# A change to a kernel

A Trainium2 kernel in Tile. Each change is traced through the code before it is run; then its result is given, and at the end why.

## The inputs

From the reference program:

~~~python
D_MODEL = 1024
BATCH = 1
SEQ = 2048
DEPTH = 1
ATTN_HEADS = 8
ATTN_KV_HEADS = 2
HEAD_DIM = 64
ATTN_GROUP = ATTN_HEADS // ATTN_KV_HEADS
ATTN_WIDTH = ATTN_HEADS * HEAD_DIM
KV_WIDTH = ATTN_KV_HEADS * HEAD_DIM
ROT_DIM = HEAD_DIM // 4
ROPE_THETA = 500000.0
IDX_HEADS = 4
IDX_DIM = 64
TOPK_MAX = 256
Q_BLOCK = 128
SSM_HEADS = 16
SSM_HEAD_DIM = 64
SSM_WIDTH = SSM_HEADS * SSM_HEAD_DIM
SSM_GROUPS = 4
SSM_HEADS_PER_GROUP = SSM_HEADS // SSM_GROUPS
SSM_STATE = 64
CONV_K = 4
CHUNK = 128
CONV_WIDTH = SSM_WIDTH + 2 * SSM_GROUPS * SSM_STATE
N_BRANCH = 2
EPS = 1e-6
SPLIT_SIZES = (ATTN_WIDTH, KV_WIDTH, KV_WIDTH, ATTN_WIDTH,
               IDX_HEADS * IDX_DIM, IDX_DIM, IDX_HEADS,
               SSM_WIDTH, SSM_WIDTH, SSM_GROUPS * SSM_STATE, SSM_GROUPS * SSM_STATE, SSM_HEADS,
               N_BRANCH * D_MODEL)
IN_WIDTH = sum(SPLIT_SIZES)
SPLIT_OFFSETS = tuple(int(o) for o in np.cumsum(SPLIT_SIZES)[:-1])
_drawn_inputs = setup_inputs
def setup_inputs(seed: int = 0) -> dict:
    key = jax.random.key(seed)
    ks = jax.random.split(key, 16)
    f32 = jnp.float32
    x = jax.random.normal(ks[0], (BATCH, SEQ, D_MODEL), f32)
    offset = jax.random.randint(ks[1], (BATCH, 1), 0, 4096, dtype=jnp.int32)
    positions = jnp.arange(SEQ, dtype=jnp.int32)[None, :] + offset
    norm_w = 1.0 + 0.02 * jax.random.normal(ks[2], (DEPTH, D_MODEL), f32)
    w_in = jax.random.normal(ks[3], (DEPTH, D_MODEL, IN_WIDTH), f32) * D_MODEL ** -0.5
    gate_bias = 0.01 * jax.random.normal(ks[4], (DEPTH, N_BRANCH * D_MODEL), f32)
    conv_w = jax.random.normal(ks[5], (DEPTH, CONV_K, CONV_WIDTH), f32) * CONV_K ** -0.5
    conv_b = 0.01 * jax.random.normal(ks[6], (DEPTH, CONV_WIDTH), f32)
    u = jax.random.uniform(ks[7], (DEPTH, SSM_HEADS), f32)
    dt0 = jnp.exp(u * (jnp.log(0.1) - jnp.log(0.001)) + jnp.log(0.001))
    dt_bias = dt0 + jnp.log(-jnp.expm1(-dt0))
    a_log = jnp.log(jax.random.uniform(ks[8], (DEPTH, SSM_HEADS), f32, 1.0, 16.0))
    d_skip = 1.0 + 0.1 * jax.random.normal(ks[9], (DEPTH, SSM_HEADS), f32)
    ssm_norm_w = 1.0 + 0.02 * jax.random.normal(ks[10], (DEPTH, SSM_WIDTH), f32)
    w_branch_a = jax.random.normal(ks[11], (DEPTH, ATTN_WIDTH, D_MODEL), f32) * ATTN_WIDTH ** -0.5
    w_branch_b = jax.random.normal(ks[12], (DEPTH, SSM_WIDTH, D_MODEL), f32) * SSM_WIDTH ** -0.5
    w_out = jax.random.normal(ks[13], (DEPTH, D_MODEL, D_MODEL), f32) * D_MODEL ** -0.5
    final_norm_w = 1.0 + 0.02 * jax.random.normal(ks[14], (D_MODEL,), f32)
    return {"x": x, "positions": positions, "norm_w": norm_w, "w_in": w_in, "gate_bias": gate_bias,
            "conv_w": conv_w, "conv_b": conv_b, "dt_bias": dt_bias, "a_log": a_log, "d_skip": d_skip,
            "ssm_norm_w": ssm_norm_w, "w_branch_a": w_branch_a, "w_branch_b": w_branch_b,
            "w_out": w_out, "final_norm_w": final_norm_w}
def setup_inputs(seed=0):
    import zlib
    import numpy as np
    out = dict(_drawn_inputs(seed))
    spreads = {}
    factors = {'norm_w': 3.604,
     'gate_bias': 27.472,
     'conv_b': 26.036,
     'ssm_norm_w': 94.564,
     'final_norm_w': 23.659,
     'd_skip': 27.241}
    for name, (base, spread) in spreads.items():
        noise = np.random.default_rng([zlib.crc32(name.encode()), seed]).standard_normal(out[name].shape)
        drawn = base * np.exp(spread * noise) if base else spread * noise
        out[name] = __import__('jax').numpy.asarray(drawn.astype(out[name].dtype))
    for name, factor in factors.items():
        out[name] = (out[name] * factor).astype(out[name].dtype)
    return out
~~~

## The kernel

This version passes the check below. Parts that the changes do not touch are left out, as marked.

~~~python
import math
from contextlib import ExitStack
import numpy as _np
import concourse.bass as bass
import concourse.tile as tile
from concourse import mybir
from concourse.masks import make_identity
FT = mybir.dt.float32
F16 = mybir.dt.float16
BF = mybir.dt.bfloat16
I32 = mybir.dt.int32
U8 = mybir.dt.uint8
I8 = mybir.dt.int8
AF = mybir.ActivationFunctionType
OP = mybir.AluOpType
AX = mybir.AxisListType
PSUM = bass.MemoryType.PSUM
DRAM = bass.MemoryType.DRAM
P = 128
S = 2048
D = 1024
NT = S // P
KC = D // P
H = 8
G = 2
HD = 64
IH = 4
NH = 16
# ... lines 29 to 32 left out
C_ZB, C_XB, C_BB, C_CB, C_DT, C_GT = 1604, 2628, 3652, 3908, 4164, 4180
TINY = 2.0 ** -126
BIG = 3.0e38
def MARK(label):
    pass
def _chain(*gens):
    for g in gens:
        yield from g
def _run_all(gen):
    while True:
        try:
            next(gen)
        except StopIteration as e:
            return e.value
def _take(gen, n):
    for _ in range(n):
# ... lines 49 to 62 left out
def _zip(a, b, na, nb):
    ia = ib = 0
    la = lb = True
    while la or lb:
        if la and (not lb or ia * nb <= ib * na):
            try:
                w = next(a)
                ia += 1
                yield w
            except StopIteration:
                la = False
        elif lb:
            try:
                w = next(b)
                ib += 1
                yield w
            except StopIteration:
                lb = False
def interleave(main, sides):
    total = max(1e-9, main[1])
    done, pos = 0.0, [0.0] * len(sides)
    for w in main[0]:
        done += w
        for k, (gen, ln) in enumerate(sides):
            while pos[k] is not None and pos[k] < ln * done / total:
                try:
                    pos[k] += next(gen)
                except StopIteration:
                    pos[k] = None
    for k, (gen, ln) in enumerate(sides):
        if pos[k] is not None:
            for _ in gen:
                pass
# ... lines 96 to 104 left out
XG = (0,), (1,), (2, 3)
SQE = "AVAA"
SPE = "PAAA"
TRE = "VA", "VA", "VA", "VA"
GB0 = 0
ORD = 'x0', 'p', 'b', 'x1', 'x2', 'x3', 'x'
# ... lines 111 to 131 stand in the diff
T_CNT = 4.5
F_FIN = 1.0
def hybrid_block(ctx, tc, a, out, dbg=None):
    nc = tc.nc
    V, A, PL, PE, SP = nc.vector, nc.scalar, nc.gpsimd, nc.tensor, nc.sync
    def pool(name, bufs, **kw):
        return ctx.enter_context(tc.tile_pool(name=name, bufs=bufs, **kw))
    x_d = a["x"][0]
    w_d = a["w_in"][0]
    cst = pool("cst", 1)
    dram = pool("dram", 1, space=DRAM)
    sm = pool("sm", 4)
    xctx = ExitStack()
    xp = xctx.enter_context(tc.tile_pool(name="xp", bufs=1))
    wpA = xctx.enter_context(tc.tile_pool(name="wpA", bufs=1))
    sctx = ExitStack()
    wsA = sctx.enter_context(tc.tile_pool(name="wsA", bufs=1))
    xsctx = ExitStack()
    xs = xsctx.enter_context(tc.tile_pool(name="xs", bufs=1))
    psc = ExitStack()
    psA = psc.enter_context(tc.tile_pool(name="psA", bufs=3, space=PSUM))
    psT = psc.enter_context(tc.tile_pool(name="psT", bufs=3, space=PSUM))
    psL = psc.enter_context(tc.tile_pool(name="psL", bufs=2, space=PSUM))
    def accps(shape, dt=FT):
        return psA.tile(shape, dt, name="acc", tag="acc")
    def trps(shape, dt=FT):
        return psT.tile(shape, dt, name="trp", tag="trp")
    def lgps0(shape, dt=FT):
        return psL.tile(shape, dt, name="lgp", tag="lgp")
    lgps = lgps0
    used = []
    wsc = cst.tile([P, 2 * 32], I32, name="wsc")
    wns = cst.tile([P, 32, KC], FT, name="wns")
    def pow2(f2, name):
        t = sm.tile([P, 1], I32, name=name + "t", tag="p2t")
        k = len(used)
        used.append(name)
# ... lines 169 to 183 left out
        for _ in range(3):
# ... lines 185 to 188 left out
    def weights_g(src, n, kc, name, stage, wp, wtag, junk=None):
# ... lines 190 to 198 left out
        ac = sm.tile([P, 1], FT, name=name + "a", tag="wac")
        A.activation(lo if junk is None else junk[0], st, AF.Square, accum_out=ac)
# ... lines 201 to 205 left out
        PE.matmul(pf, mxn, ac, start=True, stop=True)
# ... lines 207 to 246 left out
    id16 = cst.tile([P, P], F16, name="id16")
# ... lines 248 to 254 left out
    PL.affine_select(triu, triu, pattern=[[1, P]], compare_op=OP.is_ge, fill=0.0, base=0, channel_multiplier=-1)
# ... lines 256 to 267 left out
    mxs = mx[:, 1:2]
# ... lines 269 to 287 left out
        for _ in range(4):
# ... lines 289 to 301 left out
    def xstart():
# ... lines 303 to 305 left out
        def sq(k, o):
# ... lines 307 to 357 left out
        A.activation(th, xt, AF.Square, accum_out=ss)
        V.tensor_scalar(ss, ss, 2.0 ** -20 / D, EPS * 2.0 ** -20, OP.mult, OP.add)
        rs = rsqrt(ss, 1, "xr", p0)
        A.activation(th, xt, AF.Copy, scale=rs)
# ... lines 362 to 365 left out
    def proj(ps, i, hi, lo, first=True, last=True):
# ... lines 367 to 394 left out
    def dt_steps(b, pd):
# ... lines 396 to 413 left out
        A.activation(e, e, AF.Exp, scale=-1.0)
# ... lines 415 to 429 left out
        PE.matmul(pc, triu, fl(da), start=True, stop=True)
        V.tensor_copy(fl(acm[:, bs]), pc)
        pt_ = trps([P, N])
        PE.matmul(pt_, ones, fl(da), start=True, stop=True)
# ... lines 434 to 437 left out
        pv = pt_.rearrange("p (i j r) -> p i j r", j=NH // 2, r=2)
# ... lines 439 to 459 left out
    def conv(ps, m, cws, mi, cp, dst):
# ... lines 461 to 464 left out
        ac = cp.tile([P, 512], FT, name="cac", tag="cac")
# ... lines 466 to 471 left out
    def projT(ps, b, hi, lo, m, t0=0, t1=512):
# ... lines 473 to 490 left out
    X = {0}
    def load_i(c0, n, key, wp, tag, ws):
        MARK("ssdW")
        hi, lo, _, _ = yield from weights_g(w_d[:, c0:c0 + n], n, KC, key, ws, wp, tag)
        W[key] = hi, lo
    def load_dt(ws, wp):
        MARK("dt")
        hi, lo, _, inv = yield from weights_g(w_d[:, C_DT:C_DT + NH], NH, KC, "dt", ws, wp, "wd")
# ... lines 499 to 575 left out
        for hf in range(2):
# ... lines 577 to 579 left out
    def scan(u):
# ... lines 581 to 588 left out
        hs = slice(4 * g, 4 * g + 4)
# ... lines 590 to 639 left out
        def tail():
# ... lines 641 to 645 left out
            for k in range(4):
                MARK("ssdT")
                hl = sp.tile([P, 2, 256], F16, name="ohl")
# ... lines 649 to 682 left out
        while key not in W:
# ... lines 684 to 688 left out
    def idx_tiles(i0, i1, p1):
        for i in range(i0, i1):
# ... lines 691 to 698 left out
            hl = p1.tile([P, 6, 2, HD], F16, name="hl")
# ... lines 700 to 715 left out
    for k, _ in enumerate(xstart()):
# ... lines 717 to 719 left out
    if True:
        ra_ = dict(reuse_waits="tile")
        actx, cctx, ectx = ExitStack(), ExitStack(), ExitStack()
        sp = actx.enter_context(tc.tile_pool(name="sp", bufs=2, **ra_))
        xzp = actx.enter_context(tc.tile_pool(name="xzp", bufs=2, **ra_))
        bcp = actx.enter_context(tc.tile_pool(name="bcp", bufs=2, **ra_))
        cp = cctx.enter_context(tc.tile_pool(name="cp", bufs=2, **ra_))
        p0b = ectx.enter_context(tc.tile_pool(name="p0b", bufs=1, **ra_))
        pd = ectx.enter_context(tc.tile_pool(name="pd", bufs=1, **ra_))
        if True:
            xt_ = lambda *ts: _chain(*(xtile(i, p0b) for i in ts))
            wst = [_chain(load_z(0, wsA), load_x(1, wsA), load_z(1, wsA))]
            def x_stream():
                yield from xt_(4, 5)
                yield from dt_steps(0, pd)
                for b in range(1, 4):
                    yield from xt_(*range(max(6, 4 * b), 4 * b + 4))
                    X.add(b)
                    yield from dt_steps(b, pd)
            xst = x_stream()
            for u in range(-1, 15):
                tm = 20.6 if u % 2 == 0 else 30.8
                sides = []
                if u == -1:
                    sides.append((load_dt(pd, pd), 25))
                else:
                    while ("dt", u // 2 % 4) not in W:
                        next(xst, None)
                    sides.append((scan(u), 11))
                while (u + 1) // 2 % 4 not in X:
                    next(xst, None)
                if u == 9:
                    rope_tables(p0b.tile([P, D], FT, name="xt"))
                if u == 5:
                    wst[0] = _chain(load_bc(1, wsA), load_x(2, wsA), load_z(2, wsA), load_x(3, wsA), load_z(3, wsA))
                    next(wst[0], None)
                if u in (-1, 0, 6, 7, 8):
                    sides.append((_pace(wst[0], tm), tm))
                if u < 6:
                    sides.append((_pace(xst, tm), tm))
                if u == 14:
                    wst[0] = _chain(load_i(C_QI, 256, "iq", wpB, "w2", wsA), load_i(C_QI + 256, NI - 256, "ik", wpA, "w1", wsA))
                    sides.append((_pace(wst[0], tm), tm))
                    gz = projs(15)
                    interleave((_take(gz, 2), 10.2), sides)
# ... lines 765 to 767 left out
                    p1 = actx.enter_context(tc.tile_pool(name="p1a", bufs=2, **ra_))
                    interleave((_chain(gz, idx_tiles(0, NE, p1)), 10.4 + 3.4 * NE), [(scan_last(), SC15)])
                else:
                    interleave((gz if u == -1 else projs(u + 1), tm), sides)
        actx.close()
    psc.close()
    psA = psc.enter_context(tc.tile_pool(name="psA1", bufs=PA_, space=PSUM, reuse_waits="tile"))
    psT = psc.enter_context(tc.tile_pool(name="psT1", bufs=8 - PA_, space=PSUM, reuse_waits="tile"))
# ... lines 776 to 786 stand in the diff
    kk = kx.tile([P, 2, S], F16, name="kk")
    jkS = [kx.tile([P, KC, 256], I8, name="jkS")]
    for i in range(NE):
        load_k(i)
    MARK("topk")
    junkp = kx
    jkV = junkp.tile([P, S], U8, name="jkV")
    jkA = jkS[0].rearrange("p k n -> p (k n)")
    msk = dram.tile([NT, P, S], BF, name="msk")
    tie = junkp.tile([P, S], FT, name="tie")
    PL.iota(tie, pattern=[[1, S]], base=1, channel_multiplier=0, allow_small_or_imprecise_dtypes=True)
    V.tensor_scalar(tie, tie, -TINY, None, OP.mult)
# ... lines 799 to 812 stand in the diff
    cneg = cst.tile([P, 1], FT, name="cneg")
    V.memset(cneg, -(2.0 ** 60))
    nsel = cst.tile([P, NT], FT, name="nsel")
    V.memset(nsel, 0.0)
    bad = cst.tile([P, 1], I32, name="bad")
    qts = {}
    def load_q(i, lp):
        if i not in qts:
            qts[i] = lp.tile([P, IH, P], F16, name="qs", tag="qs")
            SP.dma_start_transpose(qts[i], hix[i, :, 0:IH * P])
        return qts[i]
    def scores(i, sc, lp, s1):
# ... lines 825 to 828 left out
        for c0 in range(0, n, 512):
            c1 = min(n, c0 + 512)
            for h in range(IH):
                ps = lgps([P, 512])
                PE.matmul(ps[:, :c1 - c0], qt[:, h], kk[:, 0, c0:c1], start=True, stop=False)
                PE.matmul(ps[:, :c1 - c0], qt[:, h], kk[:, 1, c0:c1], start=False, stop=True)
                r = lp.tile([P, 512], FT, name="r", tag="r")
                A.activation(r[:, :c1 - c0], ps[:, :c1 - c0], AF.Relu)
                V.scalar_tensor_tensor(sc[:, c0:c1], r[:, :c1 - c0], wix[:, i, h:h + 1],
                                       tie[:, c0:c1] if h == 0 else sc[:, c0:c1], OP.mult, OP.add,
                                       accum_out=s1[:, c0 // 512:c0 // 512 + 1] if h == IH - 1 else None)
# ... lines 840 to 844 left out
    nrm = cst.tile([P, 3], FT, name="nrm")
    od = dram.tile([P, 2, KC, D], F16, name="od")
    inv_o = []
    def early_weights():
# ... lines 849 to 853 left out
        for k, nm in enumerate(("w_branch_a", "w_branch_b", "w_out")):
# ... lines 855 to 863 left out
            ac = sm.tile([P, 1], FT, name=nm + "c", tag="wac")
# ... lines 865 to 874 left out
        for j in range(8):
# ... lines 876 to 878 left out
            hl = pre.tile([P, 2, KC, P], F16, name="phl", tag="phl")
# ... lines 880 to 885 left out
    def topk_group(tiles, scp, lp):
# ... lines 887 to 940 left out
        cnt, t1, t2, hf = st("cnt"), st("t1"), st("t2"), st("hf", 2)
        for ps_ in NPASS:
# ... lines 943 to 955 left out
                    V.tensor_scalar(t1, lo, TINY if ps_ == "P" else -2049 * TINY, None, OP.max)
# ... lines 957 to 970 left out
            V.tensor_tensor(MM[:, 1:6:2], bc_(cnt, 3), bc_(cg, 3), OP.is_ge)
            V.tensor_tensor(XX[:, 2:6], bc_(cf, 4), bc_(cnt, 4), OP.subtract)
            V.copy_predicated(SS, MM, XX)
            MMp = None if ps_ == "N" else MM
        V.reciprocal(cs, cs)
        cand = lp.tile([P, ng, 9], FT, name="cand", tag="cand")
        V.tensor_copy(cand[:, :, 0], hi[:, 0])
        for k, i in enumerate(tiles):
            n = (i + 1) * P
            V.scalar_tensor_tensor(ysc[:, :n], sct[i], hi[:, 0, k:k + 1], sct[i], OP.is_ge, OP.subtract, reverse1=True)
# ... lines 981 to 986 left out
        V.tensor_tensor(oh, kz[:, 2, None, 0:9].to_broadcast([P, ng, 9]), t1[:, 0, :, None].to_broadcast([P, ng, 9]), OP.is_equal)
        V.tensor_reduce(t2[:, 0], oh, axis=AX.X, op=OP.add)
        V.tensor_tensor(oh, oh, cand, OP.mult)
        V.tensor_reduce(t1[:, 0], oh, axis=AX.X, op=OP.add)
        V.tensor_scalar(t2, t2, 1e38, -1e38, OP.mult, OP.add)
        V.tensor_tensor(t1, t1, t2, OP.add)
        for k, i in enumerate(tiles):
            n = (i + 1) * P
            mk = ysc.bitcast(BF)[:, k % 3 * S:(k % 3 + 1) * S] if k % 3 < 2 else lp.tile([P, S], BF, name="mk", tag="mk", bufs=1)
            V.scalar_tensor_tensor(mk[:, :n], sct[i], t1[:, 0, k:k + 1], cneg.to_broadcast([P, n]), OP.is_lt, OP.mult,
                                   accum_out=nsel[:, i:i + 1])
            SP.dma_start(msk[i, :, :n], mk[:, :n])
            yield F_FIN * 1.1 * n / 960
            MARK("topk")
    def topk_stream():
        for lo_, hi_ in ((2, 9), (9, 13), (13, 16)):
            yield from topk_group(list(range(lo_, hi_)), scp, lp)
            yield 8.0
    MARK("sect")
    qd = dram.tile([NT, P, H * HD], FT, name="qd")
    zd = dram.tile([NT, P, H * HD], FT, name="zd")
# ... lines 1008 to 1015 stand in the diff
        nsec.append(name)
        return weights_g(w_d[:, c0:c0 + n], n, KC, name, wsA, wpA, f"w{1 - len(nsec) % 2}", jkS)
    class gates:
        def __init__(self, k):
            self.k = k
        def prep(self):
            k = self.k
            self.hi, self.lo, _, inv_g = yield from sect(C_GT + 256 * k, 256, f"gt{k}")
            self.gi = cst.tile([P, 1], FT, name=f"gi{k}")
            V.tensor_scalar(self.gi, inv_g, 2.0 ** -10, None, OP.mult)
            self.gb = (kv if k == 7 else ev).tile([P, 256], FT, name="gb", tag=f"gb{k // 7}")
            SP.dma_start(self.gb, a["gate_bias"][:, 256 * k:256 * k + 256].to_broadcast([P, 256]))
        def tile(self, i, ps):
            k = self.k
            t = ev.tile([P, 2, 256], FT, name="gt", bufs=GTB[0])
            V.scalar_tensor_tensor(t, ps, self.gi, self.gb[:, None, :].to_broadcast([P, 2, 256]), OP.mult, OP.add)
            A.activation(t, t, AF.Tanh, scale=0.5)
            SP.dma_start(gd[i:i + 2, :, 256 * k:256 * k + 256].rearrange("i p n -> p i n"), t)
    class silu_a:
        def __init__(self, k):
            self.k = k
        def prep(self):
            k = self.k
            self.hi, self.lo, _, inv = yield from sect(C_ZA + 256 * k, 256, f"za{k}")
            self.z = cst.tile([P, 1], FT, name=f"zi{k}")
            V.tensor_scalar(self.z, inv, 2.0 ** -11, None, OP.mult)
        def tile(self, i, ps):
            k = self.k
            t = ev.tile([P, 2, 256], FT, name="zt2", tag="gt", bufs=GTB[0])
            A.activation(t, ps, AF.Tanh, scale=self.z)
            V.scalar_tensor_tensor(t, t, 1.0, ps, OP.add, OP.mult)
            SP.dma_start(zd[i:i + 2, :, 256 * k:256 * k + 256].rearrange("i p n -> p i n"), t)
    class keys:
        def prep(self):
            self.hi, self.lo, _, self.inv = yield from sect(C_K, 256, "kv")
        def tile(self, i, ps):
            t = ev.tile([P, 2, 4, HD], FT, name="kvt", tag="gt", bufs=GTB[0])
# ... lines 1053 to 1065 stand in the diff
    class queries:
        def __init__(self, k):
            self.k = k
        def prep(self):
            k = self.k
            self.hi, self.lo, _, self.inv = yield from sect(C_Q + 256 * k, 256, f"q{k}")
        def tile(self, i, ps):
            k = self.k
            t = ev.tile([P, 2, 4, HD], FT, name="qt2", tag="gt", bufs=GTB[0])
            A.activation(t, ps.rearrange("p i (h d) -> p i h d", d=HD), AF.Copy, scale=2.0 ** -15)
            rope(t, 4, i, ev, 2)
            SP.dma_start(qd[i:i + 2, :, 256 * k:256 * k + 256].rearrange("i p n -> p i n"), t.rearrange("p i h d -> p i (h d)"))
    def project(secs, preps):
        for _ in preps[0]:
            pass
        for k, sec in enumerate(secs):
            nxt = preps[k + 1] if k + 1 < len(secs) else iter(())
            for i in range(0, NT, 2):
                MARK("sect")
                ps = accps([P, 2, 256])
                for h in range(2):
                    proj(ps[:, h], i + h, sec.hi, sec.lo, h == 0, h == 1)
                    if h == 1:
                        sec.tile(i, ps)
                    if i + h in ((SQ0, *range(PF0, PF0 + 10)) if k == 0 else range(10)):
                        next(nxt, None)
                    if i + h in ((13, 15) if k == 0 else (9, 13)) and k + 2 < len(secs):
# ... lines 1093 to 1098 stand in the diff
    secs = [gates(k) for k in range(7)] + zas + qs_ + [kvs, gates(7)]
    preps = [sec.prep() for sec in secs]
    for i, _ in enumerate(idx_tiles(NE, NT, p1)):
        for _ in range((1, 0, 1, 0, 2, 2, 2, 2, 0, 0)[i]):
            next(preps[0])
        if i == 9:
            next(preps[1])
    ictx.close()
    xsctx.close()
    ev = sctx.enter_context(tc.tile_pool(name="ev", bufs=1, reuse_waits="tile"))
    pre = kctx.enter_context(tc.tile_pool(name="pre", bufs=1, side="right"))
    scp = kctx.enter_context(tc.tile_pool(name="scp", bufs=1, side="right"))
    lp = kctx.enter_context(tc.tile_pool(name="lp", bufs=2, side="right"))
    ptk = project(secs, preps)
    for _ in _take(ptk, PRE):
        pass
    interleave((_take(ptk, NTK - PRE), (NTK - PRE) * 2.6), [(topk_stream(), TK), (early_weights(), 68)])
    ra = cst.tile([P, 1], FT, name="ra")
    io = cst.tile([P, 1], FT, name="io")
    kctx.close()
    wb = pool("wb", 1, side="right", reuse_waits="tile")
    wpa = [wb.tile([P, 4, D], F16, name=f"wpa{k}") for k in range(2)]
    wpb = [wb.tile([P, KC, D], F16, name=f"wpb{k}") for k in range(2)]
    def late_weights():
# ... lines 1123 to 1130 left out
        na, nb_ = wns[:, 30, :4], wns[:, 31, :KC]
        for k in range(2):
            V.tensor_scalar(na[:, 2 * k:2 * k + 2], zas[k].z.to_broadcast([P, 2]), s_a, None, OP.mult)
        V.tensor_scalar(nb_, snw, s_b, None, OP.mult)
        jobs = [(a["w_branch_b"][0], KC, nb_, wpb, q) for q in range(4)] + [(a["w_branch_a"][0], 4, na, wpa, q) for q in range(4)]
# ... lines 1136 to 1140 left out
        for k, (_, kc, ns, dst, q) in enumerate(jobs):
            st, cs_ = sts.pop(0), slice(256 * q, 256 * q + 256)
            if k == PNK:
                ne = sm.tile([P, NT], FT, name="ne")
                V.tensor_tensor(ne, nsel, kz[:, 3], OP.not_equal)
                nb = sm.tile([P, 1], FT, name="nb")
                V.tensor_reduce(nb, ne, axis=AX.X, op=OP.add)
                pn = trps([P, 1])
                PE.matmul(pn, ones, nb, start=True, stop=True)
                V.tensor_scalar(bad, pn, 0.5, None, OP.is_gt)
            for c in range(kc):
                PL.tensor_scalar(dst[0][:, c, cs_], st[:, c], ns[:, c:c + 1], 0.0, OP.mult, OP.add)
                V.scalar_tensor_tensor(dst[1][:, c, cs_], st[:, c], ns[:, c:c + 1], dst[0][:, c, cs_], OP.mult, OP.subtract)
                yield 1
            if k + 2 < len(jobs):
                sts.append(load(*jobs[k + 2]))
    with tc.tile_pool(name="wsF", bufs=2, side="right", reuse_waits="tile") as wsF:
        jkS[0] = wsF.tile([P, KC, 256], I8, name="jkS2", bufs=1)
# ... lines 1159 to 1173 stand in the diff
        return psF.tile(shape, FT, name="fi2", tag="fi2")
    def rowscale(f2, name, pool_):
        t = pool_.tile([P, 1], I32, name=name + "t", tag="rs1")
        s = pool_.tile([P, 1], I32, name=name + "s", tag=name + "s")
        v = pool_.tile([P, 1], I32, name=name + "v", tag=name + "v")
        V.tensor_scalar(t, f2.bitcast(I32), 24, None, OP.logical_shift_right)
# ... lines 1180 to 1184 left out
    def split_T(src, s, t, dst, nb, pe=False):
        A.activation(t[:, 0], src, AF.Copy, scale=s)
        n = nb * P // (2 if nb == KC else 1)
        for c in range(0, nb * P, n):
            V.scalar_tensor_tensor(t[:, 1, c:c + n], src[:, c:c + n], s, t[:, 0, c:c + n], OP.mult, OP.subtract)
# ... lines 1190 to 1193 left out
        m = KC // nb
        for hl in range(0, 2, m):
            pp = lgps2([P, m, nb, P], F16)
            for a in range(m):
                for k in range(nb):
                    PE.transpose(pp[:, a, k], t[:, hl + a, k * P:(k + 1) * P], id16)
# ... lines 1200 to 1300 stand in the diff
        va = ac.tile([P, 1], FT, name="va", bufs=NQ)
        V.tensor_copy(va, v_a)
        oT = ac.tile([P, 2, 4, P], F16, name="oT", bufs=NQ)
        yield
        yield from split_T(oaf, s_a, t, oT, 4, i == NT - 1)
# ... lines 1306 to 1351 stand in the diff
        MARK("finM")
        obt = fi.tile([P, 2, KC, P], F16, name="obt", bufs=1)
        SP.dma_start_transpose(obt.rearrange("p a k t -> p (a k) t"), obn[i].rearrange("t a d -> t (a d)"))
        mg = fi.tile([P, D], FT, name="mg", bufs=1)
        f2 = fi.tile([P, 2], FT, name="f2m")
        t = fi.tile([P, 2, D], F16, name="spm", bufs=1)
        for nh in range(2):
            cs_ = slice(512 * nh, 512 * nh + 512)
            gt = fi.tile([P, 2, 512], FT, name="gtl")
            SP.dma_start(gt, gd[i].rearrange("p (b n) -> p b n", b=2)[:, :, 512 * nh:512 * nh + 512])
            pa = fips([P, 512])
            for k in range(4):
                MARK("finM")
                PE.matmul(pa, oT[:, 0, k], wpa[0][:, k, cs_], start=(k == 0), stop=False)
                PE.matmul(pa, oT[:, 0, k], wpa[1][:, k, cs_], start=False, stop=False)
                PE.matmul(pa, oT[:, 1, k], wpa[0][:, k, cs_], start=False, stop=(k == 3))
                yield 0.64
            pb = fips([P, 512])
            for k in range(KC):
                MARK("finM")
                PE.matmul(pb, obt[:, 0, k], wpb[0][:, k, cs_], start=(k == 0), stop=False)
                PE.matmul(pb, obt[:, 0, k], wpb[1][:, k, cs_], start=False, stop=False)
                PE.matmul(pb, obt[:, 1, k], wpb[0][:, k, cs_], start=False, stop=(k == KC - 1))
                yield 0.64
            MARK("finM")
            f1 = fi.tile([P, 1], FT, name="f1")
# ... lines 1378 to 1381 left out
            A.activation(t[:, 1, cs_].bitcast(BF), mg[:, cs_], AF.Square, accum_out=f2[:, nh:nh + 1])
        V.tensor_tensor(f2[:, 0:1], f2[:, 0:1], f2[:, 1:2], OP.add)
        s_m, v_m = rowscale(f2[:, 0:1], "rm", fi)
        mT = fi.tile([P, 2, KC, P], F16, name="mT", bufs=1)
        yield from split_T(mg, s_m, t, mT, KC, i == NT - 1)
        st_[-1 - i] = (mT, v_m)
    def fin_O(i, fi):
        rows = slice(i * P, (i + 1) * P)
        mT, v_m = st_.pop(-1 - i)
        MARK("finO")
        xr = [fi.tile([P, 512], FT, name="xr", bufs=3) for _ in range(2)]
# ... lines 1393 to 1399 stand in the diff
            for k in range(KC):
                MARK("finO")
                PE.matmul(pq, mT[:, 0, k], wout[0][:, k, cs_], start=(k == 0), stop=False)
                PE.matmul(pq, mT[:, 0, k], wout[1][:, k, cs_], start=False, stop=False)
                PE.matmul(pq, mT[:, 1, k], wout[0][:, k, cs_], start=False, stop=(k == KC - 1))
                yield 0.64
            MARK("finO")
            f2 = fi.tile([P, 1], FT, name="f2")
            V.tensor_tensor(f2, v_m, io, OP.mult)
            V.scalar_tensor_tensor(xr[nh], pq, f2, xr[nh], OP.mult, OP.add)
            A.activation(sq, xr[nh], AF.Square, accum_out=s1[:, nh:nh + 1])
        V.tensor_scalar(s1[:, 0:1], s1[:, 0:1], s1[:, 1:2], None, OP.add)
        V.tensor_scalar(s1[:, 0:1], s1[:, 0:1], 1.0 / D, EPS, OP.mult, OP.add)
        rs = rsqrt(s1[:, 0:1], 1, "fr", fi)
        for nh in range(2):
            cs_ = slice(512 * nh, 512 * nh + 512)
# ... lines 1416 to 1423 stand in the diff
            for k in range(2):
                SP.dma_start(wout[k][:, c], od[:, k, c])
                yield
        SP.dma_start(fnw, a["final_norm_w"].rearrange("(o d) -> o d", o=1).to_broadcast([P, D]))
    def last(i):
        if i == NT - 1:
            flush()
        return
        yield
    def fin_stream(first):
        for i in range(NT):
            o = fin_O(i - 1, fi) if i else iter(())
            while i not in oTs:
                yield None
            if i == NT - 1:
                yield from _take(o, 8)
            mg_ = fin_M(i, fi)
            if i == 0:
                lw = load_out() if first else iter(())
                for w in mg_:
                    yield w
                    next(lw, None)
            elif i < NT - 1:
                yield from _take(mg_, MO)
                yield from _zip(mg_, o, ZM, 16)
            else:
                yield from mg_
                yield from o
        yield from fin_O(NT - 1, fi)
    GTB[0] = 4
    sctx.close()
# ... lines 1455 to 1495 stand in the diff
    def exact_topk(gp):
        nonlocal kk, tie, lgps
        lgps = lgps2
        kk = gp.tile([P, 2, S], F16, name="kk2", bufs=1)
        tie = gp.tile([P, S], FT, name="tie2", bufs=1)
        for i in range(NT):
            load_k(i)
        PL.iota(tie, pattern=[[1, S]], base=1, channel_multiplier=0, allow_small_or_imprecise_dtypes=True)
        V.tensor_scalar(tie, tie, -TINY, None, OP.mult)
        left = gp.tile([P, S], FT, name="left", bufs=1)
        PL.iota(left, pattern=[[-1, S]], base=S, channel_multiplier=0, allow_small_or_imprecise_dtypes=True)
        qts.clear()
        for i in range(2, NT):
            n = (i + 1) * P
            x = gp.tile([P, S], FT, name="xsc", tag="xsc", bufs=1)
            y = gp.tile([P, S], FT, name="ysc2", tag="ysc2", bufs=1)
            jk = gp.tile([P, S], U8, name="jk2", tag="jk2", bufs=1)
            s1 = gp.tile([P, 4], FT, name="s12", tag="s12")
            _run_all(scores(i, x, gp, s1))
# ... lines 1515 to 1519 left out
            for b in range(31, -1, -1):
# ... lines 1521 to 1523 left out
                V.tensor_scalar(jk[:, :n], x[:, :n], thr.bitcast(FT), 0.0, OP.is_ge, OP.add, accum_out=cnt)
                V.tensor_scalar(ge, cnt, 256.0, None, OP.is_ge)
# ... lines 1526 to 1531 left out
            V.tensor_scalar(jk[:, :n], x[:, :n], T, 0.0, OP.is_gt, OP.add, accum_out=cnt)
# ... lines 1533 to 1535 left out
            for b in range(11, -1, -1):
                V.tensor_scalar(t, t, 2.0 ** b, None, OP.add)
                V.tensor_scalar(jk[:, :n], y[:, :n], t, 0.0, OP.is_ge, OP.add, accum_out=cnt)
# ... lines 1539 to 1541 left out
            mk = gp.tile([P, S], BF, name="mk2", tag="mk2", bufs=1)
            V.scalar_tensor_tensor(mk[:, :n], x[:, :n], T, y[:, :n], OP.is_le, OP.mult)
            SP.dma_start(msk[i, :, :n], mk[:, :n])
    with tc.If(nc.values_load(bad[0:1, 0:1], min_val=0, max_val=1) > 0):
        with tc.tile_pool(name="gp", bufs=2) as gp:
# ... lines 1547 to 1550 left out
def _rank():
    from statistics import NormalDist
    n = _np.arange(1, S + 1)
# ... lines 1554 to 1556 left out
    c = _np.broadcast_to(_np.stack([k, -(2.0 ** 60) * _np.maximum((k + 1) * P - TOPK, 0)]), (P, 2, NT))
    return _np.ascontiguousarray(_np.concatenate([r, c], 1), dtype=_np.float32)
CONSTS = {"rank": _rank}
_INS = ["x", "positions", "norm_w", "w_in", "gate_bias", "conv_w", "conv_b", "dt_bias", "a_log", "d_skip",
        "ssm_norm_w", "w_branch_a", "w_branch_b", "w_out", "final_norm_w"]
# ... lines 1562 to 1568 stand in the diff
        arrays["in_" + name] = v
        aps[name] = nc.dram_tensor("in_" + name, v.shape, mybir.dt.from_np(v.dtype), kind="ExternalInput").ap()
    for name, f in CONSTS.items():
        v = f()
        arrays["in_" + name] = v
        aps[name] = nc.dram_tensor("in_" + name, v.shape, FT, kind="ExternalInput").ap()
    o = nc.dram_tensor("out_x", (S, D), FT, kind="ExternalOutput").ap()
# ... lines 1576 to 1579 left out
    return r.results[0]["out_x"].reshape(1, S, D)
~~~

## The check

Each version is built for the chip and then run in the instruction-level simulator with its race detector on. The run must end, and the outputs must be finite and agree with the reference within bounds. A version can fail by a data race, a semaphore race, a deadlock, NaN or inf, wrong values, a read of memory that it has not written, or a refusal by the build. The simulator fills memory that was never written with NaN and refuses most reads of bytes that still belong to an earlier tile. Tile gives a tile its slot at its first write; tiles of one tag take their slots in the order in which the code first writes them, while other ready work may be reordered; a deadlock over slots is found when the kernel is built. The race detector takes semaphore waits and drains, with what follows from them, as order. Queue order serves between TensorE's matmuls and transposes, except in the row-tile case below; on another engine it does not order a compute instruction's write after an earlier compute instruction's read, whatever the distance. It also counts as data races, when nothing orders them, two engines on one PSUM bank and 32-partition quadrant, reads included; two matmuls from different row tiles of one tiling mode into one bank and quadrant; and two Pool instructions in which different Q7 cores both read or both write the same 16 partitions, the cores being counted from each operand's start partition. A wait on an engine's compute instruction covers its earlier compute instructions. Most reads of SBUF or PSUM bytes last written under another tensor's name are refused, padding included.

## Change 1, to the kernel above

~~~diff
--- before.py
+++ after.py
@@ -111,21 +111,16 @@
 EK = 4
 PRE2 = 8
 PNK = 3
-PLD = 2
 SQ0 = 5
 PF0 = 6
 NA = 2
-LAG = 3
-PB = 3
+LAG = 2
+CH = 1024
+XB = 3
+TB = 4
 SPY = 2.0
-QY = 0.3
-PHA = 4
-PL_ = 2
-PQ_ = 2
-PM = 0
-XO = 0
+PL_ = 4
 PA_ = 6
-A_F = 1.2
 XT = 2.0, 8.0
 DVE0 = 1000.0
 T_OPS = 1.5
@@ -776,11 +771,6 @@
     lgps = accps
     MARK("idx")
     kv = pool("kv", 1, side="right", reuse_waits="tile")
-    lnb = kv.tile([P, 1], FT, name="lnb")
-    V.memset(lnb, 8 * math.log(2.0))
-    q2t = [kv.tile([P, H, P], F16, name="q2t")]
-    for t in q2t:
-        V.memset(t, 0.0)
     kctx = ExitStack()
     kx = kctx.enter_context(tc.tile_pool(name="kx", bufs=1, side="right", reuse_waits="tile"))
     p1 = ictx.enter_context(tc.tile_pool(name="p1", bufs=2, reuse_waits="tile"))
@@ -799,14 +789,9 @@
     cbias = cst.tile([P, P], FT, name="cbias")
     V.memset(cbias, 0.0)
     PL.affine_select(cbias, cbias, pattern=[[-1, P]], compare_op=OP.is_ge, fill=-BIG, base=0, channel_multiplier=1)
-    cmask = cst.tile([P, P], BF, name="cmask")
+    cmask = cst.tile([P, 2 * P], BF, name="cmask")
     V.memset(cmask, 0.0)
-    PL.affine_select(cmask, cmask, pattern=[[-1, P]], compare_op=OP.is_ge, fill=-(2.0 ** 60), base=0, channel_multiplier=1)
-    idb = cst.tile([P, P], BF, name="idb")
-    V.tensor_copy(idb, id16)
-    cmaskT = cst.tile([P, 1, P], BF, name="cmaskT")
-    V.memset(cmaskT, 0.0)
-    PL.affine_select(cmaskT[:, 0], cmaskT[:, 0], pattern=[[1, P]], compare_op=OP.is_ge, fill=-(2.0 ** 60), base=0, channel_multiplier=-1)
+    PL.affine_select(cmask[:, P:], cmask[:, P:], pattern=[[-1, P]], compare_op=OP.is_ge, fill=-(2.0 ** 60), base=0, channel_multiplier=1)
     ysc = junkp.tile([P, S], FT, name="ysc")
     kz = cst.tile([P, 4, NT], FT, name="kz")
     SP.dma_start(kz, a["rank"])
@@ -1008,8 +993,7 @@
     gd = dram.tile([NT, P, 2 * D], FT, name="gd")
     KK = kv.tile([P, G, 2, S], F16, name="KK")
     KHt, K2t = ([KK[:, g, j] for g in range(G)] for j in range(2))
-    Vt = kv.tile([P, NT, G, 130], F16, name="Vt")
-    V.memset(Vt, 1.0)
+    Vt = kv.tile([P, NT, G, 2 * HD], F16, name="Vt")
     nsec = []
     GTB = [3]
     def sect(c0, n, name):
@@ -1053,13 +1037,12 @@
             A.activation(t, ps.rearrange("p i (h d) -> p i h d", d=HD), AF.Copy, scale=2.0 ** -15)
             rope(t[:, :, 0:2], 2, i, ev, 2)
             ks = ev.tile([P, 2, G, 2, P], F16, name="kst", tag="gt", bufs=GTB[0])
-            PL.memset(ks[:, :, :, 1, 66:128], 0.0)
-            PL.memset(ks[:, :, :, 1, 64:66], 2.0 ** 15)
             for hf in range(2):
                 V.tensor_copy(ks[:, :, :, 0, hf * 64:hf * 64 + 64], t[:, :, 0:2])
-            V.tensor_tensor(ks[:, :, :, 1, 0:64], t[:, :, 0:2], ks[:, :, :, 0, 0:64], OP.subtract)
+            for hf in range(2):
+                V.tensor_tensor(ks[:, :, :, 1, hf * 64:hf * 64 + 64], t[:, :, 0:2], ks[:, :, :, 0, 0:64], OP.subtract)
             V.tensor_copy(Vt[:, i:i + 2, :, 0:64], t[:, :, 2:4])
-            V.tensor_tensor(Vt[:, i:i + 2, :, 65:129], t[:, :, 2:4], Vt[:, i:i + 2, :, 0:64], OP.subtract)
+            V.tensor_tensor(Vt[:, i:i + 2, :, 64:128], t[:, :, 2:4], Vt[:, i:i + 2, :, 0:64], OP.subtract)
             for k in range(2):
                 SP.dma_start_transpose(KK[:, :, :, (i + k) * P:(i + k + 1) * P].rearrange("p g j t -> p (g j) t"),
                                        ks[:, k].rearrange("p g j n -> p (g j n)"))
@@ -1093,6 +1076,7 @@
                         next(preps[k + 2])
                     yield 2.6
     qsc = [cst.tile([P, 1], FT, name=f"qsc{k}") for k in range(2)]
+    nqsc = [cst.tile([P, 1], FT, name=f"nqsc{k}") for k in range(2)]
     kvs = keys()
     qs_ = [queries(k) for k in range(2)]
     zas = [silu_a(k) for k in range(2)]
@@ -1159,15 +1143,15 @@
         interleave((_take(ptk, 192 - EK - NTK), (192 - EK - NTK) * 2.6), [(late_weights(), 48)])
     for k in range(2):
         V.tensor_scalar(qsc[k], qs_[k].inv, kvs.inv, HD ** -0.5 * 2.0 ** 10, OP.mult, OP.mult)
+        V.tensor_scalar(nqsc[k], qsc[k], -1.0, None, OP.mult)
     V.tensor_scalar(ra, ra, kvs.inv, None, OP.mult)
     MARK("wfin")
     psc.close()
     psL = pool("psL2", PL_, space=PSUM, reuse_waits="tile")
-    psQ = pool("psQ", PQ_, space=PSUM, reuse_waits="tile") if PQ_ else psL
     psO = pool("psO", 2, space=PSUM, reuse_waits="tile")
-    psA = psc.enter_context(tc.tile_pool(name="psS", bufs=6 - PL_ - PQ_, space=PSUM, reuse_waits="tile"))
+    psA = psc.enter_context(tc.tile_pool(name="psS", bufs=6 - PL_, space=PSUM, reuse_waits="tile"))
     fi = at = pw = None
-    lag = 1
+    wide = 2 * P
     def lgps2(shape, dt=FT):
         return psL.tile(shape, dt, name="lg2", tag="lg2")
     def fips(shape):
@@ -1200,101 +1184,88 @@
             A.copy(dst[:, hl:hl + m], pp)
             yield KC * 0.056
     NQ = 3
-    st_, oTs, mts = {}, {}, {}
-    def load_mt(i):
-        mts[i] = at.tile([P, NT, P], BF, name="mkt")
-        SP.dma_start_transpose(mts[i][:, 0:i + 1], msk[i, :, 0:(i + 1) * P])
-    def att_A(i):
+    st_, oTs, mks, Qs, pend, tails = {}, {}, {}, {}, [], []
+    LNB = 8 * math.log(2.0)
+    def load_mk(i):
+        mks[i] = at.tile([P, wide if wide < S else S], BF, name="mka")
+        SP.dma_start(mks[i][:, :(i + 1) * P], msk[i, :, :(i + 1) * P])
+    def prep_q(i):
         MARK("attA")
-        n = (i + 1) * P
-        nck = (n + 511) // 512
-        q32 = at.tile([P, H, HD], FT, name="q32")
+        q32 = at.tile([P, H, HD], FT, name="q32", bufs=1)
         SP.dma_start(q32.rearrange("p h d -> p (h d)"), qd[i])
-        mk = None
-        if i >= 2:
-            mk = at.tile([P, n if lag == 1 else S], BF, name="mka", bufs=1)
-            SP.dma_start(mk[:, :n], msk[i, :, :n])
-            if lag > 1:
-                load_mt(i)
         yield 1.0
         MARK("attA")
-        q1 = at.tile([P, H, 2, HD], F16, name="q1", bufs=1)
-        q2 = q2t[0]
+        while tails:
+            _run_all(tails.pop(0))
+        q1 = at.tile([P, H, 2, HD], F16, name="q1", tag="spa", bufs=1)
         V.tensor_copy(q1[:, :, 0], q32)
         V.tensor_tensor(q1[:, :, 1], q32, q1[:, :, 0], OP.subtract)
-        A.copy(q2[:, :, 0:64], q1[:, :, 0])
-        yield 0.5
-        MARK("attA")
-        Q1 = ac.tile([P, H, P], F16, name="Q1", bufs=2)
-        SP.dma_start_transpose(Q1, q1.rearrange("p h a d -> p (h a d)"))
-        yield QY
-        mxs_ = at.tile([P, H, 4], FT, name="mxs")
-        for h in range(H):
-            for c in range(nck):
-                MARK("attA")
-                c0, c1 = c * 512, min(n, c * 512 + 512)
-                ps = psQ.tile([P, 512], FT, name="lq", tag="lq" if PQ_ else "lg2")
-                PE.matmul(ps[:, :c1 - c0], Q1[:, h], KHt[h // 4][:, c0:c1], start=True, stop=True)
-                jk = pw.tile([P, 512], BF, name="jk", tag="jk", bufs=1)
-                if i >= 2:
-                    V.tensor_tensor_reduce(jk[:, :c1 - c0], ps[:, :c1 - c0], mk[:, c0:c1], 1.0, -BIG, OP.add, OP.max, mxs_[:, h, c:c + 1])
-                else:
-                    if i == 1:
-                        V.tensor_reduce(mxs_[:, h, 1:2], ps[:, 0:P], axis=AX.X, op=OP.max)
-                    V.tensor_tensor_reduce(jk[:, :P], ps[:, n - P:n], cmask, 1.0, -BIG, OP.add, OP.max, mxs_[:, h, 0:1])
-                yield (c1 - c0) / 2400
-        MARK("attA")
-        rm = at.tile([P, H], FT, name="rm")
-        V.tensor_reduce(rm, mxs_[:, :, :(2 if i == 1 else nck)], axis=AX.X, op=OP.max)
-        V.tensor_scalar(rm, rm, -(2.0 ** -15), None, OP.mult)
-        V.tensor_copy(q2[:, :, 64], rm)
-        V.tensor_tensor(q2[:, :, 65], rm, q2[:, :, 64], OP.subtract)
-        yield 0.5
-        MARK("attA")
-        Q2 = ac.tile([P, H, P], F16, name="Q2", bufs=2)
-        SP.dma_start_transpose(Q2, q2.rearrange("p h n -> p (h n)"))
-        st_[i] = (Q1, Q2)
-        yield 0.5
-    pend, plo, tails = [], [], []
-    def pv():
-        MARK("attB")
-        if len(plo) >= (PLD if lag > 1 else 1):
-            pv_lo()
-        i, g, j, ph, pl, B = pend.pop(0)
-        if j == 0:
-            B["po"] = [psO.tile([P, 2, 256], FT, name="po", tag="po") for _ in range(2)]
-        for h in range(4):
-            PE.matmul(B["po"][h // 2][:, h % 2, 0:129], ph[:, h], Vt[:, j, g, 0:129], start=(j == 0 and h % 2 == 0), stop=False)
-        plo.append((i, g, j, pl, B))
-        while j == i and plo:
-            pv_lo()
-    def pv_lo():
-        i, g, j, pl, B = plo.pop(0)
-        po, oa = B["po"], B["oa"]
-        for h in range(4):
-            PE.matmul(po[h // 2][:, h % 2, 0:65], pl[:, h], Vt[:, j, g, 0:65], start=False, stop=(j == i and h % 2 == 1))
-        if j == i:
+        Qs[i] = ac.tile([P, H, P], F16, name="Q1", bufs=2)
+        SP.dma_start_transpose(Qs[i], q1.rearrange("p h a d -> p (h a d)"))
+        yield 2.0
+    def weights_h(i, h, B):
+        n = (i + 1) * P
+        g = h // 4
+        xm = pw.tile([P, wide], FT, name="xm", bufs=XB if wide == S else 2)
+        mxs_ = at.tile([P, 4], FT, name="mxs", bufs=4)
+        c = 0
+        for c0 in range(0, n, 512):
+            MARK("attL")
+            c, c1 = c0 // 512, min(n, c0 + 512)
+            ps = lgps2([P, 512])
+            PE.matmul(ps[:, :c1 - c0], Qs[i][:, h], KHt[g][:, c0:c1], start=True, stop=False)
+            PE.matmul(ps[:, :c1 - c0], Qs[i][:, h], K2t[g][:, c0:c1], start=False, stop=True)
+            mk = mks[i][:, c0:c1] if i >= 2 else cmask[:, 2 * P - n:]
+            V.tensor_tensor_reduce(xm[:, c0:c1], ps[:, :c1 - c0], mk, 1.0, mxs_[:, c - 1:c] if c else -BIG, OP.add, OP.max, mxs_[:, c:c + 1])
+            yield (c1 - c0) * 0.85e-3
+        yield None
+        MARK("attL")
+        nb = at.tile([P, 1], FT, name="nb", bufs=4)
+        V.tensor_scalar(nb, mxs_[:, c:c + 1], nqsc[g], LNB, OP.mult, OP.add)
+        A.activation(xm[:, :n], xm[:, :n], AF.Exp, bias=nb, scale=qsc[g], accum_out=B["den"][:, h:h + 1])
+        parts = []
+        for k0 in range(0, n, CH):
+            w = min(CH, n - k0)
+            hl = pw.tile([P, 2 * min(CH, wide)], F16, name="hl", bufs=2)
+            A.copy(hl[:, :w], xm[:, k0:k0 + w])
+            PL.tensor_tensor(hl[:, w:2 * w], xm[:, k0:k0 + w], hl[:, :w], OP.subtract)
+            pT = pw.tile([P, 2 * min(CH, wide) // P, P], F16, name="pT", bufs=TB)
+            SP.dma_start_transpose(pT[:, :2 * w // P], hl[:, :2 * w])
+            parts.append((k0 // P, w // P, pT))
+        pend.append((i, h, parts, B))
+    def values_h():
+        i, h, parts, B = pend.pop(0)
+        g, r = h // 4, h % 4
+        if r == 0:
+            B["po"] = psO.tile([P, 4, P], FT, name="po", tag="po")
+        po = B["po"]
+        for j0, nb_, pT in parts:
+            for b in range(nb_):
+                MARK("attV")
+                j = j0 + b
+                PE.matmul(po[:, r], pT[:, b], Vt[:, j, g], start=(r == 0 and j == 0), stop=False)
+                PE.matmul(po[:, r, 0:HD], pT[:, nb_ + b], Vt[:, j, g, 0:HD], start=False, stop=(r == 3 and j == i))
+                if b % 4 == 3 or b == nb_ - 1:
+                    yield (b % 4 + 1) * 0.086
+        if r == 3:
+            if g == 0:
+                while tails:
+                    _run_all(tails.pop(0))
+                B["oa"] = at.tile([P, H, HD], FT, name="oa", bufs=1)
+            MARK("attV")
             rc = at.tile([P, 4], FT, name="rc")
-            for b in range(2):
-                pob = po[b]
-                oag = oa[:, 4 * g + 2 * b:4 * g + 2 * b + 2]
-                rcb = rc[:, 2 * b:2 * b + 2]
-                V.reciprocal(rcb, pob[:, :, 64])
-                if XO == 2:
-                    for h in range(2):
-                        A.activation(oag[:, h], pob[:, h, 0:64], AF.Copy, scale=rcb[:, h:h + 1])
-                        V.scalar_tensor_tensor(oag[:, h], pob[:, h, 65:129], rcb[:, h:h + 1], oag[:, h], OP.mult, OP.add)
-                else:
-                    V.tensor_copy(oag, pob[:, :, 0:64])
-                    V.tensor_tensor(oag, oag, pob[:, :, 65:129], OP.add)
-                    (V if XO else PL).tensor_tensor(oag, oag, rcb[:, :, None].to_broadcast([P, 2, HD]), OP.mult)
+            oag = B["oa"][:, 4 * g:4 * g + 4]
+            V.reciprocal(rc, B["den"][:, 4 * g:4 * g + 4])
+            A.copy(oag, po[:, :, 0:HD])
+            V.tensor_tensor(oag, oag, po[:, :, HD:2 * HD], OP.add)
+            PL.tensor_tensor(oag, oag, rc[:, :, None].to_broadcast([P, 4, HD]), OP.mult)
             if g == G - 1:
                 tails.append(tail(i, B))
     def tail(i, B):
-        MARK("attB")
+        MARK("attT")
         oaf = B["oa"].rearrange("p h d -> p (h d)")
         V.tensor_tensor(oaf, oaf, B["za"].rearrange("p h d -> p (h d)"), OP.mult)
-        t = at.tile([P, 2, H * HD], F16, name="spa", bufs=1)
+        t = at.tile([P, 2, H * HD], F16, name="spa", tag="spa", bufs=1)
         f2 = at.tile([P, 1], FT, name="f2a")
         A.activation(t[:, 1].bitcast(BF), oaf, AF.Square, accum_out=f2)
         s_a, v_a = rowscale(f2, "ra", at)
@@ -1306,46 +1277,22 @@
         oTs[i] = (oT, va)
     def flush():
         while pend:
-            pv()
+            _run_all(values_h())
         while tails:
             _run_all(tails.pop(0))
-    def att_B(i):
-        Q1, Q2 = st_.pop(i)
-        mt = mts.pop(i, None)
-        MARK("attB")
-        B = {"za": at.tile([P, H, HD], FT, name="za"), "oa": at.tile([P, H, HD], FT, name="oa", bufs=1)}
+    def att(i):
+        B = {"den": at.tile([P, H], FT, name="den", bufs=2), "za": at.tile([P, H, HD], FT, name="za")}
         SP.dma_start(B["za"].rearrange("p h d -> p (h d)"), zd[i])
-        for g in range(G):
-            for j in range(i + 1):
-                MARK("attB")
-                js = slice(j * P, (j + 1) * P)
-                hs = slice(4 * g, 4 * g + 4)
-                ps = lgps2([P, 4, P])
-                masked = i >= 2 or j == i
-                PE.matmul(ps, KHt[g][:, js], Q1[:, hs], start=True, stop=False)
-                onP = masked and j % 8 < PM
-                PE.matmul(ps, K2t[g][:, js], Q2[:, hs], start=False, stop=not onP)
-                p32 = pw.tile([P, 4, P], FT, name="p32", bufs=PB if lag > 1 else 2)
-                if masked:
-                    mb = (mt[:, j:j + 1] if i >= 2 else cmaskT).to_broadcast([P, 4, P])
-                    if onP:
-                        PE.matmul(ps, idb, mb, start=False, stop=True)
-                    else:
-                        V.tensor_tensor(p32, ps, mb, OP.add)
-                A.activation(p32, p32 if masked and not onP else ps, AF.Exp, bias=lnb, scale=qsc[g])
-                ph = pw.tile([P, 4, P], F16, name="ph", bufs=lag + 1 if lag > 1 else 2)
-                pl = pw.tile([P, 4, P], F16, name="pl", bufs=lag + 1 + PLD if lag > 1 else 3)
-                if j % 4 < PHA:
-                    A.copy(ph, p32)
-                else:
-                    PL.tensor_scalar(ph, p32, 1.0, 0.0, OP.mult, OP.add)
-                PL.tensor_tensor(pl, p32, ph, OP.subtract)
-                pend.append((i, g, j, ph, pl, B))
-                if len(pend) > lag:
-                    pv()
+        n = i + 1
+        for h in range(H):
+            v = values_h() if len(pend) >= (LAG if wide == S else 1) else iter(())
+            ws = weights_h(i, h, B)
+            for w in _zip(iter(lambda: next(ws), None), v, (n + 3) // 4, (n + 3) // 4):
                 if tails and next(tails[0], True) is True:
                     tails.pop(0)
-                yield 1.0
+                yield w
+            for _ in ws:
+                pass
     def fin_M(i, fi):
         rows = slice(i * P, (i + 1) * P)
         oT, v_a = oTs.pop(i)
@@ -1393,7 +1340,7 @@
         for nh in range(2):
             SP.dma_start(xr[nh], x_d[rows, 512 * nh:512 * nh + 512])
         s1 = fi.tile([P, 2], FT, name="s1")
-        sq = fi.tile([P, 512], BF, name="sq", bufs=1)
+        sq = fi.tile([P, 512], I8, name="sq", bufs=1)
         for nh in range(2):
             cs_ = slice(512 * nh, 512 * nh + 512)
             pq = fips([P, 512])
@@ -1416,8 +1363,8 @@
             V.scalar_tensor_tensor(xr[nh], xr[nh], rs, fnw[:, cs_], OP.mult, OP.mult)
             SP.dma_start(out[rows, cs_], xr[nh])
         yield 0.1
-    tA = lambda i: 2.0 + QY + 8 * (i + 1) * P / 2400
-    tB = lambda i: 2.0 * (i + 1)
+    tA = 3.0
+    tB = lambda i: 8 * (i + 1) * (0.85 * 0.128 + 0.086)
     T_FIN = 12 * 2 * 0.64 + 8 * 2 * 0.64 + 1.4
     def load_out():
         for c in range(KC):
@@ -1455,41 +1402,44 @@
     ac = pool("ac", 1, side="right", reuse_waits="tile")
     def early_att():
         for i in range(NA):
-            yield from att_A(i)
-            yield from att_B(i)
+            yield from prep_q(i)
+            yield from att(i)
             flush()
-        yield from att_A(NA)
+        yield from prep_q(NA)
     with tc.tile_pool(name="ev2", bufs=1, reuse_waits="tile") as ev, tc.tile_pool(name="at0", bufs=1, reuse_waits="tile") as at, \
             tc.tile_pool(name="pw0", bufs=2, reuse_waits="tile") as pw:
         ea = early_att()
         next(ea)
         for _ in _take(ptk, PRE2):
             pass
-        interleave((ptk, (16 + EK - PRE2) * 2.6), [(ea, sum(tA(i) + tB(i) for i in range(NA)) + tA(NA) - 1)])
+        interleave((ptk, (16 + EK - PRE2) * 2.6), [(ea, sum(tA + tB(i) for i in range(NA)) + tA - 1)])
     xctx.close()
     psc.close()
-    psF = pool("psF", 6 - PL_ - PQ_, space=PSUM, reuse_waits="tile")
+    psF = pool("psF", 6 - PL_, space=PSUM, reuse_waits="tile")
     wf = pool("wf", 1, reuse_waits="tile")
     wout = [wf.tile([P, KC, D], F16, name=f"wo{k}") for k in range(2)]
     fnw = wf.tile([P, D], FT, name="fnw")
     def attention(first):
-        nonlocal fi, at, pw, lag
-        lag = LAG
+        nonlocal fi, at, pw, wide
+        wide = S
         with tc.tile_pool(name="fi", bufs=2, reuse_waits="tile") as fi, tc.tile_pool(name="at", bufs=2, reuse_waits="tile") as at, \
                 tc.tile_pool(name="pw", bufs=3, reuse_waits="tile") as pw:
             if not first:
-                _run_all(att_A(0))
+                _run_all(prep_q(0))
             i0 = NA if first else 0
+            mks.clear()
             if first:
-                load_mt(NA)
+                load_mk(NA)
             fs = fin_stream(first)
             wt = [max(tB(i), T_MIN) for i in range(NT)]
             rate = (NT - 1) * T_FIN / sum(wt[i0:])
             for i in range(i0, NT):
                 sides = [(_pace(fs, rate * wt[i]), rate * wt[i])]
                 if i + 1 < NT:
-                    sides.append((att_A(i + 1), A_F * tA(i + 1)))
-                interleave((_chain(att_B(i), last(i)), tB(i)), sides)
+                    if i + 1 >= 2 and i + 1 not in mks:
+                        load_mk(i + 1)
+                    sides.append((prep_q(i + 1), 1.25 * tA))
+                interleave((_chain(att(i), last(i)), tB(i)), sides)
             for _ in fs:
                 pass
     attention(True)
@@ -1562,7 +1512,7 @@
 def kernel(**inputs):
     import concourse.bacc as _bacc
     from concourse.bass_utils import run_bass_kernel_spmd as _run
-    nc = _bacc.Bacc("TRN2", target_bir_lowering=False, num_devices=1)
+    nc = _bacc.Bacc("TRN2", target_bir_lowering=False, num_devices=1, dynamic_dma_scratch_size=512)
     arrays, aps = {}, {}
     for name in _INS:
         v = _np.ascontiguousarray(inputs[name])
~~~

### Trace

1. The diff, hunk by hunk.
 - Constants: `LAG=2`, `CH=1024`, `XB=3`, `TB=4`, `PL_=4`. `PQ_`, `PHA`, `PM` and others go.
 - `lnb` and `q2t` leave pool kv.
 - `cmask` becomes `[P, 2P]`. `idb` and `cmaskT` go.
 - `Vt` goes from 130 to 128 columns, without its memset.
 - keys: the two Pool memsets of `ks` go, and the residual is written to both halves.
 - `nqsc` is new in cst.
 - PSUM: psQ goes, psL2 has 4 banks, psO 2, psS/psF 2.
 - att_A, att_B, pv and pv_lo become `prep_q`, `weights_h`, `values_h` and `att`. New tiles are `xm`, `hl`, `pT`, `den` and `nb`. `q1` and the tail's `t` share tag "spa".
 - fin_O: `sq` becomes I8.
 - Schedule: `tA`, `tB`, `load_mk`, and `wide` 256 then 2048.
 - `dynamic_dma_scratch_size=512`.

2. PSUM count. psL2 4 + psO 2 + psS 2 = 8, and later psF takes the 2 of psS. `po` is [P,4,P] FT = 2048 B, one bank. `lg2` is 512 fp32, one bank. The old split was 2+2+2+2, so the total stays at 8.

3. `po` accumulation. Only `r == 0 and j == 0` has `start`. The Trainium skill's PSUM page says this clears the whole bank's bits on the quadrants written. Heads r=1..3 then meet clear bits at their first j and overwrite, after which they add. Tile 0, r=1: first matmul to `po[:, 1]` overwrites 128 columns, and the second adds to 0:64. All 128 partitions are written each time. Two groups use different slots. No bits are lost.

4. Key and query algebra. `q1` transposed per head gives rows 0-63 q_hi and 64-127 q_lo. `KHt` rows are k_hi twice, `K2t` rows k_lo twice. The sum is (q_hi+q_lo)(k_hi+k_lo). Without the memsets, are bytes of `ks[..., 1, :]` left unwritten? The loop `for hf in range(2)` writes 0:64 and 64:128, so all 128 are written before the transpose.

5. `Vt`. 0:64 and 64:128 are written for every i pair by `keys.tile`. `values_h` reads `Vt[:, j, g]`, 128 columns. Column 64 no longer has to be 1, since the denominator comes from `accum_out=B["den"][:, h:h+1]`. Both numerator and denominator carry the factor 256 from `LNB`, which cancels in `rc`.

6. `cmask`. i=0: n=128, slice 128:256, the triangle. i=1: n=256, slice 0:256, zeros then the triangle. The memset covers all 256. For i>=2, `mks[i]` is used. att(2) follows `load_mk(NA)`, and later tiles are loaded one ahead. mka has 2 slots: `load_mk(4)` is emitted before att(3), when all reads of `mks[2]` (in att(2)) are already emitted. In the second attention, `mks.clear()` is followed by loads from i+1=2.

7. Maximum chain. Chunk 0 starts from -BIG, chunk c from `mxs_[:, c - 1:c]`, written by the preceding VectorE instruction. The skill's Vector page says that the DRAIN after every DVE op does not make such a read safe. Tile tracks the tile's accesses and adds the wait. For n=2048 c ends at 3, matching the 4 columns. The operands are one PSUM tensor, one bf16 SBUF tensor and one fp32 [P,1]: one PSUM input, which is allowed. Whether the builder accepts a tensor for this initial value is not printed; the engine does take pointer scalars, so this stays a small risk.

8. Exponential. `nb = -max*qsc + LNB`, then exp(qsc*x + nb) ≤ 256, fp16-safe. Masked entries sit near -2^60 before scaling, as in the replaced code. ACT writes xm in place. Head h uses `qsc[h // 4]`, and one q section is 256 columns = 4 heads.

9. `hl` and `pT`. Early: wide=256, hl has 512 columns; n=128 fills 0:256, and pT blocks 0:2 are transposed. Tile 8: n=1152, parts w=1024 (16 blocks) and w=128 (2 blocks). Tile 15: two parts of 1024. `pT[:, b]` is the high part, `pT[:, nb_ + b]` the low part. Everything read is written by the transpose.

10. Can pT's 4 slots deadlock? At head h, pend holds h-2 and h-1. `_zip` drains `values_h` of h-2 before `for _ in ws` writes h's parts. Live parts are h-1's 2 and h's 2, so 4 = `TB`. The sentinel `yield None` ends the `iter(...)` side without ending ws, so the exp part still runs. The slots suffice on code order alone.

11. Tag "spa", one slot: could q1 be written while a tail is half emitted? `prep_q` runs `while tails: _run_all(tails.pop(0))` before q1, and q1's transpose is emitted in the same segment, so no tail starts between. `oa`, one slot: tails are emptied before a new one. Both are 2048 B.

12. Q1, two slots: `prep_q(i+1)` needs the slot of i-1, whose matmuls were emitted in att(i-1). `den` and `za` of i are last read during att(i+1), before i+2 comes. oT, three slots: the tail of i falls in att(i+1), after heads 0 and 1. The final-stage stream is paced in the same proportion as before, apart from `T_MIN`, and fin_M(i-3) does not depend on oT(i). No cycle appears.

13. Evacuation of `po`: `A.copy(oag, po...)` then VectorE adds to `oag`, reading what ACT wrote. That dependency keeps the two engines off the bank together. Pool multiplies only in SBUF.

14. `sq` in I8: the squares may leave the int8 range, but nobody reads `sq`, and `accum_out` is fp32. Conversion is finite either way.

15. Space in bytes, attention phase. pw: old 6144+4096+6144+1024 = 17408; new 24576+8192+16384 = 49152; +31744. at: old 27264, new 19072; -8192. ac: -4096. kv: -2048-128-32 = -2208. cst: about -192. fi: -512. Net +16544. The scratch shrinks from 16384 to 512, giving 15872. The rest, 672 B, must have been free. Printed pools of the new version: kv about 25 KiB, wb 48, ac 10, wf 36, fi about 31, at 18.6, pw 48, sum about 216.6 KiB of 223.5. The cst tiles are partly left out; those printed come to about 3.4 KiB. It probably fits, with little room.

16. A 512 B scratch matters to DMAs issued from Pool. Every printed `dma_start` is on SP, which needs no ring in SBUF. Left-out lines cannot be checked.

17. Weighing. No race, stale read or arithmetic fault is found. The riskiest new access is the pT reuse, closed by the drain of `values_h` before the new parts with `TB=4`. What remains is the build: the tight space and the tensor as initial value. The forecast is a pass, with a refusal by the build as the main alternative.

Verdict before the run: it passes the check (chance of passing: 77 in 100).

### Result

The version passed the check. It also gave the right result on a Trainium2 chip.

## Why change 1 passed

A near version deadlocked:

~~~text
DeadlockException: Deadlock detected!
Tile mka_18916 (needed by I-18917, InstDMACopy from kernel.py::1191) is waiting for a slot of tag 'mka' (without tag= or offset=, a tile's tag is its name) of pool 'at' (bufs=2); all of that tag's slots are held by mka_18572, mka_18574.
Tile lg2_19400 (needed by I-19401, InstMatmult from kernel.py::1216) is waiting for a slot of tag 'lg2' (without tag= or offset=, a tile's tag is its name) of pool 'psL2' (bufs=4); all of that tag's slots are held by lg2_19306, lg2_19340, lg2_19357, lg2_19378.
[cut]
~~~

From that version to this one:

~~~diff
--- before.py
+++ after.py
@@ -1428,4 +1428,5 @@
                 _run_all(prep_q(0))
             i0 = NA if first else 0
+            mks.clear()
             if first:
                 load_mk(NA)
~~~

The fragile place is the dictionary `mks`, which `attention` fills and `weights_h` reads. `def attention(first)` also serves a fallback pass; its call is in left-out lines, likely under `tc.If` after `exact_topk`. There `mks.clear()` empties the dictionary, so `i + 1 not in mks` holds and `load_mk(i + 1)` makes new tiles in that pass's own pool `at`.

The near version lacks only that line. Its second pass would find keys 2 to 15 present, skip every load, and read the first pass's tiles through `mks[i]`. Tile's release depends on all accessors of a tile. The first pass's masks 2 and 3 would therefore stay held until reads that come after the whole first pass.

The message fits: `mka_18916` waits with both slots held by `mka_18572` and `mka_18574`. These are likely mask 4 against masks 2 and 3, since `load_mk(NA)` and `load_mk(3)` are emitted almost together. The full `lg2` tag is likely a consequence, as scores queue behind the missing mask. With the line, the last reads of mask 2 are in `att(2)`, before `load_mk(4)`.

The trace in hindsight. The forecast was right. Step 6 decided it: it places the reads of `mks[2]` in `att(2)` and notes that `mks.clear()` makes the second pass load afresh. It does not say that stale entries would hold both slots, and step 17 ranks `pT` reuse as the riskiest access instead; that reuse does close as step 10 counts it, 2 + 2 = 4.

Recounted: 8 banks, net +16544 B against 15872 B freed, 672 B over.

The result settles the doubts of step 7 (a tensor as initial value), step 15 (space) and step 16 (the small scratch). Steps 15 and 16 rested partly on left-out lines, and step 12's pacing on the unseen `T_MIN`.

To carry over. When a change keeps tiles in a dictionary that a function called twice fills only if a key is absent, check that it is emptied before the second call. A later read of an old entry keeps that tile's slot held through the whole first pass.
